# A change to a kernel

A Trainium2 kernel in raw Bass. Each change is traced through the code before it is run; then its result is given, and at the end why.

## The inputs

From the reference program:

~~~python
D_MODEL = 2048
BATCH = 1
SEQ = 256
DEPTH = 1
DEC_BATCH = 8
DEC_SEQ = 16
PAST_LEN = 256
CHUNK = 64
D_POOL = D_MODEL // 4
POOL_WINDOWS = (2, 4, 8, 16)
N_POOL_GROUPS = len(POOL_WINDOWS)
POOL_GROUP = D_POOL // N_POOL_GROUPS
POOL_HIST = max(POOL_WINDOWS) - 1
D_ATTN = D_MODEL - D_POOL
HEAD_DIM = 64
V_DIM = 2 * HEAD_DIM
N_HEADS = D_ATTN // V_DIM
ROT_DIM = HEAD_DIM // 4
ROPE_THETA = 500000.0
Q_BLOCK = 128
D_IN = D_POOL + 3 * D_ATTN
PEER_HEADS = 8
N_KEYS = 128
N_EXPERTS = N_KEYS * N_KEYS
D_KEY = 256
D_HALF = D_KEY // 2
PEER_TOPK = 16
PEER_BLOCK = 128
EPS = 1e-6
kernel_name = "hybrid_pool_diffattn_peer_stream_step"
_drawn_inputs = setup_inputs
def setup_inputs(seed: int = 0) -> dict:
    key = jax.random.key(seed)
    ks = jax.random.split(key, 24)
    f32 = jnp.float32
    nrm = lambda k, shp: jax.random.normal(k, shp, f32)
    return {
        "x_prompt": nrm(ks[0], (BATCH, SEQ, D_MODEL)),
        "x_sample": nrm(ks[1], (DEC_BATCH, DEC_SEQ, D_MODEL)),
        "cache_k": nrm(ks[2], (DEPTH, DEC_BATCH, PAST_LEN, N_HEADS, 2, HEAD_DIM)),
        "cache_v": nrm(ks[3], (DEPTH, DEC_BATCH, PAST_LEN, N_HEADS, V_DIM)),
        "state_pool": nrm(ks[4], (DEPTH, DEC_BATCH, POOL_HIST, D_POOL)),
        "norm1_g": 1.0 + 0.02 * nrm(ks[5], (DEPTH, D_MODEL)),
        "w_in": nrm(ks[6], (DEPTH, D_MODEL, D_IN)) * D_MODEL ** -0.5,
        "w_pool": nrm(ks[7], (DEPTH, N_POOL_GROUPS, POOL_GROUP, POOL_GROUP)) * POOL_GROUP ** -0.5,
        "pool_scale": 1.0 + 0.02 * nrm(ks[8], (DEPTH, D_POOL)),
        "q_norm_g": 1.0 + 0.02 * nrm(ks[9], (DEPTH, HEAD_DIM)),
        "k_norm_g": 1.0 + 0.02 * nrm(ks[10], (DEPTH, HEAD_DIM)),
        "lambda_q1": 0.1 * nrm(ks[11], (DEPTH, HEAD_DIM)),
        "lambda_k1": 0.1 * nrm(ks[12], (DEPTH, HEAD_DIM)),
        "lambda_q2": 0.1 * nrm(ks[13], (DEPTH, HEAD_DIM)),
        "lambda_k2": 0.1 * nrm(ks[14], (DEPTH, HEAD_DIM)),
        "subln_g": 1.0 + 0.02 * nrm(ks[15], (DEPTH, V_DIM)),
        "w_out": nrm(ks[16], (DEPTH, D_MODEL, D_MODEL)) * D_MODEL ** -0.5,
        "norm2_g": 1.0 + 0.02 * nrm(ks[17], (DEPTH, D_MODEL)),
        "w_pq": nrm(ks[18], (DEPTH, D_MODEL, PEER_HEADS * D_KEY)) * D_MODEL ** -0.5,
        "sub_keys": nrm(ks[19], (DEPTH, 2, N_KEYS, D_HALF)) * D_HALF ** -0.5,
        "u_tab": nrm(ks[20], (DEPTH, N_EXPERTS, D_MODEL)) * D_MODEL ** -0.5,
        "v_tab": nrm(ks[21], (DEPTH, N_EXPERTS, D_MODEL)) * PEER_HEADS ** -0.5,
    }
def setup_inputs(seed=0):
    import zlib
    import numpy as np
    out = dict(_drawn_inputs(seed))
    spreads = {}
    factors = {'pool_scale': 50.08, 'q_norm_g': 2.983, 'subln_g': 36.058, 'norm2_g': 19.117}
    for name, (base, spread) in spreads.items():
        noise = np.random.default_rng([zlib.crc32(name.encode()), seed]).standard_normal(out[name].shape)
        drawn = base * np.exp(spread * noise) if base else spread * noise
        out[name] = __import__('jax').numpy.asarray(drawn.astype(out[name].dtype))
    for name, factor in factors.items():
        out[name] = (out[name] * factor).astype(out[name].dtype)
    return out
~~~

## The kernel

This version passes the check below. Parts that the changes do not touch are left out, as marked.

~~~python
import math
from contextlib import ExitStack
import numpy as np
import concourse.bass as bass
from concourse import mybir
P = 128
D = 2048
KC = D // P
SEQ, DEC_B, DEC_S, PAST = 256, 8, 16, 256
NT = (SEQ + DEC_B * DEC_S) // P
T = NT * P
DPOOL, DATT, HEADS, HD, VD = 512, 1536, 12, 64, 128
# ... lines 13 to 19 left out
QS = HD ** -0.5
NEG = -3.0e38
W = 512
KQ = 4
# ... lines 24 to 35 left out
TU = SEQ
# ... lines 37 to 57 left out
C_ID, C_IOTA, C_ROPE, C_PM, C_SM, C_SEL, C_CV, C_INV = 0, 128, 256, 304, 368, 608, 736, 738
C_AD = C_INV + 64
C_END = C_AD + 6
# ... lines 61 to 84 left out
def hybrid_layer(nc, I, O):
# ... lines 86 to 89 left out
    with ctx:
# ... lines 91 to 94 left out
        def at(name, kb, shape, dt=F32):
            return nc.alloc_sbuf_tensor_at(name, shape, dt, offset=base + int(kb * KB))
        xTh = at("xT_hi", 0, [P, KC, T], F32R)
        xTl = at("xT_lo", 24, [P, KC, T], F32R)
# ... lines 99 to 101 left out
        cst = at("cst", 96, [P, C_END])
        m0 = 96 + (C_END * 4) / KB
        prm = at("prm", m0, [P, 512])
        MX, WK = 101.5, 149.5
# ... lines 106 to 114 left out
        ssx = prm[:, 140:143]
        rtx = prm[:, 144:147]
        rrx = prm[:, 148:151]
        ss48 = prm[:, 152:200]
        rt48 = prm[:, 200:248]
        rr48 = prm[:, 248:296]
        so16 = prm[:, 296:312]
        ro16 = prm[:, 312:328]
        rn16 = prm[:, 328:344]
        pst = prm[:, 344:364].rearrange("p (s c) -> p s c", s=2)
        sst = prm[:, 364:370]
# ... lines 126 to 136 stand in the diff
        vc = at("v_cache", WK + 26, [P, 2, 2, GW])
        oall = at("o_all", WK + 34, [P, 16, P])
        sq = at("qk_squares", WK + 42, [P, 6 * GW])
        kTc = at("kT_cache", WK + 42, [P, 2, HG, PAST])
# ... lines 141 to 154 left out
        dT = at("pool_d", 14.25, [P, 4, T])
        ptok = at("pool_tok", 0, [P, NT, W])
        hist = at("pool_hist", WK + 42, [P, W])
        wpl = at("w_pool", WK + 44, [P, 4, P])
        hh = at("h", WK, [P, NT, D])
        scores = at("scores", MX, [P, NT, D])
# ... lines 161 to 166 stand in the diff
        ti = at("top_index", WK + 51, [P, NT, 16, 16], U32)
        tf = at("top_index_f", WK + 54, [P, 16, 16])
        bv = at("best", WK + 55, [P, PH, 16])
        bi = at("best_index", WK + 40, [P, PH, 16], U32)
        bhl = at("best_hl", WK + 40.5, [P, 2, PH, 16], U32)
        bhf = at("best_hl_f", WK + 55.5, [P, 2, PH, 16])
# ... lines 173 to 176 left out
        aout = at("gelu_out", MX + 40, [P, 2, TU])
# ... lines 178 to 192 left out
        bank = [psum[:, i, :] for i in range(8)]
        pS = [psum[:, 1:3, 0:P], psum[:, 1:3, P:3 * P]]
        Gd = nc.dram_tensor("g_dense", (P, P, TD), F32, kind="Internal").ap()
        Ad = nc.dram_tensor("a_dense", (P, P, TU), F32, kind="Internal").ap()
        names = {}
        def sem(n):
            names[n] = ctx.enter_context(nc.semaphore(n))
            return names[n]
        S_const, small_in = sem("s_const"), sem("small_in")
        x_in = [sem(f"x_in{i}") for i in range(NT)]
# ... lines 203 to 210 stand in the diff
        kv_stored = sem("kv_stored")
        sT, sTe = sem("s_T"), sem("s_Te")
        p_tr, p_qkT, p_S, p_mx, p_exp, p_W, p_WT, p_WTe, p_o, p_oe = (sem("p_" + x) for x in "tr qkT S mx exp W WT WTe o oe".split())
        kc_in = [sem("k_cache_in0"), sem("k_cache_in1")]
        vc_in = [sem("v_cache_in0"), sem("v_cache_in1")]
        s_q, s_kt, s_kTe, s_S, s_mx, s_exp, s_M, s_w, s_we, s_o, s_oe = (sem("s_" + x) for x in "q kt kTe S mx exp M w we o oe".split())
        o_sq, o_ss, o_rt, o_n, o_t, o_hi, o_lo = (sem("o_" + x) for x in "sq ss rt n t hi lo".split())
        pl_in, pl_zero, pl_tr, pl_up, pl_d, pl_mm, pl_hi, pl_lo = (sem("pl_" + x) for x in "in zero tr up d mm hi lo".split())
        pool_out = sem("pool_out")
        h_in, h_done = sem("h_in"), sem("h_done")
        key_in, key_tr, key_ev, qT_rdy, qT_ev, sc_rdy, sc_ev = (sem(x) for x in "key_in key_tr key_ev qT_rdy qT_ev sc_rdy sc_ev".split())
        best_rdy, best_exp, rt_ready = (sem(x) for x in "best_rdy best_exp rt_ready".split())
        g_zero, g_scat = sem("g_zeroed"), sem("g_scattered")
        u_in = [sem(f"u_in{i}") for i in range(UR)]
        u_turn, u_hi_done, u_lo_done, u_used, gelu_done = (sem(x) for x in "u_turn u_hi u_lo u_used gelu_done".split())
        a_store = [sem("a_store0"), sem("a_store1")]
        ag_in = [sem("ag_in0"), sem("ag_in1")]
        v_in = [sem(f"v_in{i}") for i in range(VS)]
        row_in = [sem(f"row_in{i}") for i in range(NVB)]
        row_used = sem("row_used")
        urow_in = [sem(f"urow_in{i}") for i in range(NUB)]
        dot_done, dot_gelu = sem("dot_done"), sem("dot_gelu")
        w_mult, wh_done, wl_done, z_done, acc_done, y_done = (sem(x) for x in "w_mult wh_done wl_done z_done acc_done y_done".split())
        y_out = sem("y_out")
        pool_passed = sem("pool_passed")
        ident = cst[:, C_ID:C_ID + P]
# ... lines 237 to 247 left out
        def _(sp):
            def load(n, slot, parts, free):
                sp.wait_ge(free[0], free[1])
                for dst, src in parts:
                    sp.dma_start(dst, src).then_inc(raw_ready[slot], 16)
            def weight_step(n, slot, w, kq, cols):
                load(n, slot, [(raw[:, slot, k * W:(k + 1) * W], w[(kq * KQ + k) * P:(kq * KQ + k + 1) * P, cols])
# ... lines 255 to 260 stand in the diff
                weight_step(BASE_POOL + kq, kq % 2, I["w_in"][0], kq, ds(0, W))
            for nb in range(4):
                for i, kq in enumerate(W_OUT_ORDER):
                    weight_step(nb * 4 + (BASE_WOUT + i), i % 2, I["w_out"][0], kq, slice(nb * W, (nb + 1) * W))
            with sp.Fori(0, 4) as nb:
                for kq in range(4):
                    weight_step(nb * 4 + (BASE_WPQ + kq), kq % 2, I["w_pq"][0], kq, ds(nb * W, W))
            def u_load(m, slot):
                sp.dma_start(rawu[slot], u_v[:, ds(m, 1), :].rearrange("p o d -> p (o d)")).then_inc(u_in[slot], 16)
            def u_next(m, slot):
                sp.wait_ge(u_turn, m * 2 + (2 - 2 * UR))
                u_load(m, slot)
            def store_gelu(m, k):
                sp.wait_ge(gelu_done, m + 3)
                sp.dma_start(Ad[ds(m, 1), :, :].rearrange("o p x -> (o p) x"), aout[:, k, :]).then_inc(a_store[k], 16)
            sp.wait_ge(split_used, BASE_WPQ + 2)
            u_load(2, 2)
            u_load(3, 3)
            for m in range(2):
                sp.wait_ge(lo_done, BASE_U + m + 1)
# ... lines 281 to 299 left out
            sp.wait_ge(dot_done, DOTS)
            sp.wait_ge(g_scat, 16 * N_SCATTER)
            v_routes(0, 0)
            sp.wait_ge(u_turn, 2 * (P - 4) + 2)
            v_weights(2, 2)
            sp.wait_ge(u_turn, 2 * (P - 3) + 2)
# ... lines 306 to 309 left out
            sp.wait_ge(a_store[0], 16 * 64)
            sp.wait_ge(a_store[1], 16 * 64)
            with sp.Fori(1, P // VS) as it:
                for par in range(2):
                    sp.wait_ge(w_mult, it * 2 + (par - 1))
                    v_routes(it * 2 + par, par)
                    for q in range(2):
                        s = 2 * par + q
                        sp.wait_ge(lo_done, it * VS + (s + BASE_V - 1))
                        v_weights(it * VS + s, s)
            sp.wait_ge(row_used, SLOTS)
            sp.dma_start(y_rows[NT - 1], hh[:, NT - 1, :]).then_inc(y_out, 16)
            for t in range(NT - 1):
                for half in range(2):
                    sp.wait_ge(y_done, 4 * t + 2 * half + 2)
                    cols = slice(half * 2 * W, (half + 1) * 2 * W)
                    sp.dma_start(y_rows[t][:, cols], hh[:, t, cols]).then_inc(y_out, 16)
            sp.wait_ge(y_out, 16 * (1 + 2 * (NT - 1)))
            sp.wait_ge(kv_stored, NG * 96)
# ... lines 329 to 334 stand in the diff
            pool.dma_start(subg, I["subln_g"].rearrange("o c -> c o")).then_inc(small_in, 16)
            for m, nme in enumerate(("lambda_q1", "lambda_k1", "lambda_q2", "lambda_k2")):
                pool.dma_start(lin[:, m * HD:(m + 1) * HD], I[nme].broadcast_to([P, HD])).then_inc(small_in, 16)
# ... lines 338 to 344 stand in the diff
                    kv = I["cache_k"][0, b].rearrange("(c p) h m e -> p c (h m e)", p=P)
                    pool.dma_start(kc[:, b % 2, :, :], kv[:, :, ds(g * GW, GW)]).then_inc(kc_in[b % 2], 16)
                k_load(0)
                for b in range(DEC_B):
# ... lines 349 to 354 left out
                    if b == 1:
                        loop_wait(qk_ready, g * 2 + 2)
                        loop_wait(proj_free, g * 9 + (3 + 9))
# ... lines 358 to 366 left out
            pool.wait_ge(proj_free, 3 + 30)
            pool.dma_start(O["pool_prompt"][0, 0], ptok[P - HIST:P, 1, :]).then_inc(pool_out, 16)
            for b in range(DEC_B):
                pool.dma_start(O["pool_sample"][0, b], ptok[16 * b + 1:16 * b + 16, 2, :]).then_inc(pool_out, 16)
# ... lines 371 to 413 left out
            pool.wait_ge(u_used, P)
# ... lines 415 to 417 left out
        def _(act):
            A = nc.scalar.activation
            for one in (p_oe, s_kTe, s_exp, s_we, s_oe):
# ... lines 421 to 459 stand in the diff
            with act.Fori(0, NG) as g:
                def evac_block(blk, tiles=range(NT)):
# ... lines 462 to 468 stand in the diff
                    if s in (4, 8):
                        evac_block(m)
                        act.wait_ge(proj_free, g * 9 + (3 + 3 * m + 3))
                        A(sq[:, m * 3 * GW:(m + 1) * 3 * GW], qk[:, m, :, :].rearrange("p b c -> p (b c)"), ACT.Square).then_inc(q_sq, 1)
                    if s in (5, 9):
                        act.wait_ge(q_ss, g * 2 + (m + 1))
                        A(rt48[:, 24 * m:24 * m + 24], ss48[:, 24 * m:24 * m + 24], ACT.Sqrt, scale=1.0 / HD, bias=epsv).then_inc(q_rt, 1)
                def p_evac(h):
                    act.wait_ge(p_tr, g * 4 + (h + 1))
                    A(qkT[:, h % 2, :], bank[0][:, :], ACT.Copy).then_inc(p_qkT, 1)
                def p_exps(m):
# ... lines 480 to 482 left out
                    for c in range(2):
                        last = A(pP[:, qt, c, 0:nk], pS[qt][:, c, :], ACT.Exp,
                                 scale=QS, bias=pst[:, qt, 2 + c:3 + c], accum_out=pst[:, qt, 4 + c:5 + c])
                    last.then_inc(p_exp, 1)
                def p_wev(m):
                    nkt = m % 2 + 1
                    act.wait_ge(p_WT, g * 8 + (m + 2))
                    A(WTp[:, 0:nkt, :].rearrange("p a b -> p (a b)"), bank[3][:, 0:nkt * P], ACT.Copy).then_inc(p_WTe, 1)
                def p_oev(m):
                    act.wait_ge(p_o, g * 8 + (m + 1))
                    A(oall[:, m, :], bank[3][:, 0:P], ACT.Copy).then_inc(p_oe, 1)
# ... lines 494 to 508 left out
                for b in range(DEC_B):
                    act.wait_ge(s_mx, g * 8 + (b + 1))
                    act.wait_ge(s_w, g * 8 + (b + 1))
                    A(Ps[:, :], bank[6][:, 0:384], ACT.Exp, scale=QS, bias=sst[:, 1:2],
                      accum_out=sst[:, 2:3]).then_inc(s_exp, 1)
# ... lines 514 to 529 left out
                    A(oall[:, 8 + b, :], bank[7][:, 0:P], ACT.Copy).then_inc(s_oe, 1)
                act.wait_ge(s_oe, g * 8 + 9)
                act.wait_ge(p_oe, g * 8 + 9)
                A(sq[:, 0:D], oall[:, :, :].rearrange("p a b -> p (a b)"), ACT.Square).then_inc(o_sq, 1)
                act.wait_ge(o_ss, g + 1)
                A(ro16, so16, ACT.Sqrt, scale=1.0 / VD, bias=epsv).then_inc(o_rt, 1)
                split_hi(g * 12 + 15, 1)
                for i in range(4):
                    act.wait_ge(o_t, g * 4 + (i + 1))
                    if i < 2:
                        A(mixTh[:, ds(g * 4 + (4 + 2 * i), 2), 0:SEQ], bank[3 + i][:, :].rearrange("p (h t) -> p h t", h=2),
                          ACT.Copy, scale=subg).then_inc(o_hi, 1)
# ... lines 542 to 549 left out
            split_hi(BASE_WOUT, 0)
            act.wait_ge(o_lo, 13)
            act.wait_ge(kv_stored, NG * 96)
            act.dma_start(hist[0:DEC_B * HIST, :], I["state_pool"][0].rearrange("b j c -> (b j) c")).then_inc(pl_in, 16)
# ... lines 554 to 560 stand in the diff
            split_hi(BASE_WOUT + 1, 1)
            act.wait_ge(pl_zero, 1)
            for gg in range(4):
                act.wait_ge(pl_tr, gg + 1)
                A(ub[:, gg, 16:272], bank[3 + gg][:, 0:256], ACT.Copy)
                A(ub[:, gg, 272:528].rearrange("p (b s) -> p b s", b=8)[:, :, 16:32],
                  bank[3 + gg][:, 256:384].rearrange("p (b s) -> p b s", b=8), ACT.Copy).then_inc(pl_up, 1)
            act.wait_ge(pl_tr, 5)
            for gg in range(4):
                last = A(ub[:, gg, 272:528].rearrange("p (b s) -> p b s", b=8)[:, :, 1:16],
                         bank[7][:, gg * 120:(gg + 1) * 120].rearrange("p (b s) -> p b s", b=8), ACT.Copy)
            last.then_inc(pl_up, 1)
            split_hi(BASE_WOUT + 2, 0)
            split_hi(BASE_WOUT + 3, 1)
            for gg in range(4):
                act.wait_ge(pl_mm, gg + 1)
# ... lines 577 to 591 stand in the diff
                        act.wait_ge(qT_rdy, nb * 3 + sub + 1)
                    else:
                        act.wait_ge(split_used, BASE_WPQ + nb * 4 + 3 + 3)
# ... lines 595 to 600 stand in the diff
                    score_evac(s // 4 - 1)
            def u_hi(m, k):
                for g in range(2):
                    act.wait_ge(u_turn, 2 * m + g + 1)
                    if m >= 2:
# ... lines 606 to 615 stand in the diff
            for m in range(P):
                if m + 1 < P:
                    u_hi(m + 1, (m + 1) % 2)
                else:
                    act.wait_ge(dot_done, DOTS)
                    A(adot[:, :], adot[:, :], ACT.Gelu_apprx_tanh).then_inc(dot_gelu, 1)
                if m and tile_part(m - 1) and tile_part(m - 1)[1] == 6:
                    act.wait_ge(best_rdy, tile_part(m - 1)[0] + 1)
                    A(bv[:, :, :], bv[:, :, :], ACT.Exp).then_inc(best_exp, 1)
                gelu(m, m % 2)
            def v_hi(m, s, sets):
                act.wait_ge(v_in[s], sets * 16 + 16)
                A(vH[s], vraw[s], ACT.Copy).then_inc(hi_done, 1)
            def w_hi(j, par):
                act.wait_ge(w_mult, j + 1)
                A(wth[:, par, :, :], wt[:, par, :, :], ACT.Copy).then_inc(wh_done, 1)
# ... lines 632 to 645 left out
        def _(dve):
            V = nc.vector
            def drain():
                dve.drain()
            def refined_rsqrt(r, root, total, tmp, n):
                V.reciprocal(r, root)
                V.tensor_scalar(total, total, 1.0 / n, EPS, ALU.mult, ALU.add)
                drain()
                V.tensor_tensor(tmp, r, r, ALU.mult)
                drain()
                V.tensor_tensor(tmp, tmp, total, ALU.mult)
                drain()
                V.tensor_scalar(tmp, tmp, -0.5, 1.5, ALU.mult, ALU.add)
                drain()
                V.tensor_tensor(r, r, tmp, ALU.mult)
                drain()
            dve.sem_inc(o_lo, 1)
            dve.sem_inc(lo_done, 2)
            V.memset(epsv, EPS).then_inc(z_done, 1)
# ... lines 665 to 700 stand in the diff
            V.tensor_tensor(lin[:, 256:384].rearrange("p (m e) -> p m e", m=2), lv[:, :, 0, :], lv[:, :, 1, :], ALU.mult)
            drain()
            V.tensor_reduce(lamin[:, 0:2], lin[:, 256:384].rearrange("p (m e) -> p m e", m=2), AX.X, ALU.add).then_inc(lam_a, 1)
            dve.wait_ge(lam_b, 1)
            V.tensor_tensor(lamv, lame[:, 0:1], lame[:, 1:2], ALU.subtract)
            drain()
            V.tensor_scalar(lamv, lamv, LAM_INIT, None, ALU.add)
            drain()
            V.tensor_scalar(cvt, cst[:, C_CV + 1:C_CV + 2], lamv, None, ALU.mult)
            drain()
            V.tensor_tensor(cvec, cst[:, C_CV:C_CV + 1], cvt, ALU.subtract)
            drain()
            with dve.Fori(0, NG) as g:
                rope = cst[:, C_ROPE:C_PM].rearrange("p (t c e) -> p t c e", t=NT, c=2)
                tmp = sq[:, 0:4 * 192].rearrange("p (k t h e) -> p k t h e", k=4, t=NT, h=8)
                for s in range(SPLIT, 12):
# ... lines 717 to 723 left out
                    elif s in (6, 10):
# ... lines 725 to 728 left out
                        drain()
# ... lines 730 to 827 left out
            src, w = ub, 1
            dsts = [sA, sB, sA, sB]
            for g in range(4):
                lo_c = 2 * w - 1
                V.tensor_tensor(dsts[g][:, g:4, lo_c:UP], src[:, g:4, lo_c:UP], src[:, g:4, lo_c - w:UP - w], ALU.add)
                drain()
                src, w = dsts[g], 2 * w
# ... lines 835 to 837 left out
            for g in range(4):
# ... lines 839 to 846 left out
                drain()
                V.tensor_tensor(dT[:, g, 0:16], dT[:, g, 0:16], ub[:, g, 16:32], ALU.subtract).then_inc(pl_d, 1)
            split_lo(BASE_WOUT + 3, 1)
            for gg in range(4):
                dve.wait_ge(pl_hi, gg + 1)
                V.scalar_tensor_tensor(out=mixTl[:, gg, :], in0=bank[3 + gg][:, 0:T], scalar=pscale[:, gg:gg + 1],
                                       in1=mixTh[:, gg, :].bitcast(F32), op0=ALU.mult, op1=ALU.subtract).then_inc(pl_lo, 1)
            def add_residual(nb, tiles=range(NT)):
                for t in tiles:
                    wait_block(dve, t, 10 + nb, BASE_WOUT + 4 * nb + 3)
                    hs = hh[:, t, nb * W:(nb + 1) * W]
                    V.tensor_tensor(hs, bank[t][:, :], hs, ALU.add).then_inc(h_done, 1)
            dve.wait_ge(h_in, 48)
            for s in range(4, 16):
# ... lines 861 to 867 stand in the diff
                for t in range(NT):
                    for i in range(4 * nb, 4 * nb + 4):
                        k = slice(0, 8) if step < 3 else slice(8, 16)
                        one = scores[:, t, i * P:(i + 1) * P]
                        if step in (0, 3):
                            V.max(tv[:, t, i, k], one)
                        elif step in (1, 4):
                            V.max_index(ti[:, t, i, k], tv[:, t, i, k], one)
                        else:
                            V.match_replace(one, tv[:, t, i, 0:8], one, NEG)
# ... lines 878 to 891 stand in the diff
                                    ringH[:, k, cols].bitcast(F32), ALU.subtract).then_inc(u_lo_done, 1)
            tvh = tv[:, :, :, :].rearrange("p t (h c) k -> p t h c k", c=2)
            tfh = tf[:, :, :].rearrange("p (h c) k -> p h c k", c=2)
# ... lines 895 to 903 left out
            def routing_part(t, j):
# ... lines 905 to 928 left out
                else:
# ... lines 930 to 932 left out
                    drain()
                    V.reciprocal(bst[:, 1, :], bst[:, 0, :])
                    drain()
# ... lines 936 to 943 left out
                    drain()
                    V.tensor_scalar(routeU[:, t:t + 1, 2, :].rearrange("p o x -> p (o x)"), place, cst[:, C_AD + NT + t:C_AD + NT + t + 1],
                                    cst[:, C_AD + t:C_AD + t + 1], ALU.mult, ALU.add).then_inc(rt_ready, 1)
                drain()
            def dot(i):
                dve.wait_ge(urow_in[i % NUB], 16 * (i // NUB + 1))
                row = urow[i % NUB]
                V.tensor_tensor_reduce(row[:, :], row[:, :], xrow[:, :], 1.0, 0.0, ALU.mult, ALU.add, adot[:, i:i + 1]).then_inc(dot_done, 1)
            sweep(3 * N_SWEEPS - 1)
            dots = 0
            for m in range(P):
# ... lines 955 to 957 left out
                if tile_part(m):
                    n, j = tile_part(m)
                    routing_part(TILE_ORDER[n], j)
# ... lines 961 to 966 stand in the diff
            def w_lo(j):
                dve.wait_ge(wh_done, j + 1)
                V.tensor_tensor(wtl[:, j % 2, :, :], wt[:, j % 2, :, :], wth[:, j % 2, :, :].bitcast(F32), ALU.subtract).then_inc(wl_done, 1)
            def add_row(k):
                if k == 0:
                    dve.wait_ge(dot_gelu, 1)
                    V.tensor_tensor(wval[:, :], adot[:, :], route[:, NT - 1, 0, :], ALU.mult)
                    drain()
# ... lines 975 to 978 left out
                V.scalar_tensor_tensor(out=acc, in0=vrow[k % NVB][:, :], scalar=wval[:, k:k + 1], in1=acc,
                                       op0=ALU.mult, op1=ALU.add).then_inc(row_used, 1)
# ... lines 981 to 983 left out
            for m in range(P):
                dve.wait_ge(hi_done, BASE_V + m + 1)
                V.tensor_tensor(vL[m % VS], vraw[m % VS], vH[m % VS].bitcast(F32), ALU.subtract).then_inc(lo_done, 1)
# ... lines 987 to 1000 left out
        def _(pe):
            MM, TR = nc.tensor.matmul, nc.tensor.transpose
            for one in (p_WT, s_S, s_w):
                pe.sem_inc(one, 1)
            pe.sem_inc(split_used, 2)
# ... lines 1006 to 1028 stand in the diff
                if begin:
                    pe.wait_ge(*free(t))
# ... lines 1031 to 1036 stand in the diff
                    last.then_inc(split_used, 1)
                elif end:
                    last.then_inc(proj_ready, 1)
# ... lines 1040 to 1049 stand in the diff
                for s in range(AHEAD, 12):
                    for t in range(NT - 1 if s == 11 else NT):
                        w_in_tile(s, t)
                def p_trans(h):
# ... lines 1054 to 1155 left out
            def w_out_tile(i, t):
                nb, pos = divmod(i, 4)
# ... lines 1158 to 1175 left out
            for gg in range(4):
                pe.wait_ge(pl_d, gg + 1)
                MM(bank[3 + gg][:, 0:T], wpl[:, gg, :], dT[:, gg, :], start=True, stop=True).then_inc(pl_mm, 1)
            w_out_tile(2, 2)
            pe.wait_ge(pl_lo, 4)
# ... lines 1181 to 1194 stand in the diff
                    for sub in range(4):
# ... lines 1196 to 1217 stand in the diff
            def u_turns(n, it, slot, g):
                pe.wait_ge(u_in[slot], it * 16 + 16)
                pe.wait_ge(u_lo_done, n * 2 + (g - 1))
                for i in range(8):
                    b = 8 * g + i
                    last = TR(bank[2 + b // 4][:, b % 4 * P:(b % 4 + 1) * P], rawu[slot][:, b * P:(b + 1) * P], ident)
                last.then_inc(u_turn, 1)
            def u_step(m, it, q, turns=True):
                pe.wait_ge(gelu_done, m + 1)
                for b in range(KC):
                    if turns and b in (2, 8):
                        u_turns(m + 1, it + (q + 1) // UR, (q + 1) % UR, b // 8)
                    if b % 8 == 0:
                        pe.wait_ge(u_lo_done, m * 2 + (b // 8 + 1))
                    c = slice(b * P, (b + 1) * P)
                    k = q % 2
                    last = three(bank[k][:, 0:TU], ringH[:, k, c], ringL[:, k, c], xTh[:, b, 0:TU], xTl[:, b, 0:TU], b == 0, b == KC - 1)
                last.then_inc(u_used, 1)
            pe.wait_ge(sc_ev, 4 * NT)
# ... lines 1237 to 1294 left out
~~~

## The check

Each version is built for the chip and then run in the instruction-level simulator with its race detector on. The run must end, and the outputs must be finite and agree with the reference within bounds. A version can fail by a data race, a semaphore race, a deadlock, NaN or inf, wrong values, a read of memory that it has not written, or a refusal by the build. The simulator fills memory that was never written with NaN and refuses most reads of bytes that still belong to an earlier tile.

## Change 1, to the kernel above

~~~diff
--- before.py
+++ after.py
@@ -126,11 +126,12 @@
         lamin = prm[:, 370:374]
         epsv = prm[:, 374:375]
         nwt = prm[:, 376:424]
+        gT = prm[:, 440:472]
         lin = at("lambda_in", MX + 6, [P, 384])
         xin = at("x_tiles", WK, [P, NT, D])
         gbc = at("norm_gain", WK + 24, [P, D])
         junk = at("squares", WK + 32, [P, D])
-        xs = at("x_normed", WK + 40, [P, 2, D])
+        grow = at("gain_rows", WK + 40, [P, P])
         qk = at("qk", WK, [P, 2, NT, GW])
         vs = at("v_new", WK + 12, [P, NT, GW])
         kc = at("k_cache", WK + 18, [P, 2, 2, GW])
@@ -161,6 +162,9 @@
         qTk = at("qT_keys", WK + 32, [P, 4, T])
         keyT = at("keysT", WK + 38, [P, 2, P])
         keyr = at("keys_raw", WK + 39, [P, 2, P])
+        ones = at("ones", WK + 40, [P, P])
+        diag = at("root_diag", WK + 40.5, [P, 2, P])
+        rootB = at("roots", WK + 56.5, [P, SEQ])
         cand = at("cand", WK + 32, [P, PH, 256])
         eqb = at("eq", WK + 40, [P, PH, TOPK, TOPK])
         tv = at("top_values", WK + 48, [P, NT, 16, 16])
@@ -203,8 +207,9 @@
         g_in1, g_in2 = sem("gain1_in"), sem("gain2_in")
         raw_ready = [sem("raw_ready0"), sem("raw_ready1")]
         hi_done, lo_done, split_used = sem("hi_done"), sem("lo_done"), sem("split_used")
-        n_rt, xs_ready, tr_ready, tr_hi, tr_free = (sem(x) for x in ("n_rt", "xs_ready", "tr_ready", "tr_hi", "tr_free"))
-        n_sq = sem("n_sq")
+        n_sq, n_rt, n_ready, tr_ready, tr_hi, tr_free = (sem(x) for x in "n_sq n_rt n_ready tr_ready tr_hi tr_free".split())
+        gain_turn, gain_ev = sem("gain_turned"), sem("gain_ready")
+        dg_ready, root_bc, root_ev, u_scaled = (sem(x) for x in "dg_ready root_bc root_ev u_scaled".split())
         lam_a, lam_b, lam_c = sem("lam_sums"), sem("lam_exp"), sem("lam_ready")
         proj_ready, proj_free = sem("proj_ready"), sem("proj_free")
         q_sq, q_ss, q_rt, qk_ready = sem("q_sq"), sem("q_ss"), sem("q_rt"), sem("qk_ready")
@@ -255,6 +260,8 @@
                                for k in range(KQ)], (lo_done, n + 1))
             with sp.Fori(0, NG) as g:
                 for s in range(12):
+                    if s == 1:
+                        sp.wait_ge(x_in[NT - 1], 16)
                     blk, kq = divmod(s, 4)
                     weight_step(g * 12 + s, s % 2, I["w_in"][0], kq, ds(g * GW + DPOOL + blk * DATT, W))
             for kq in range(4):
@@ -329,6 +336,9 @@
             sp.wait_ge(pool_out, 16 * 9)
         @block.gpsimd
         def _(pool):
+            xp = [I["x_prompt"][0, 0:P, :], I["x_prompt"][0, P:2 * P, :], I["x_sample"].rearrange("b s d -> (b s) d")]
+            for t in range(NT):
+                pool.dma_start(xin[:, t, :], xp[t]).then_inc(x_in[t], 16)
             for m, nme in enumerate(("q_norm_g", "k_norm_g")):
                 pool.dma_start(gqk[:, m, :], I[nme].broadcast_to([P, HD])).then_inc(small_in, 16)
             pool.dma_start(pscale, I["pool_scale"][0].rearrange("(g c) -> c g", c=P)).then_inc(small_in, 16)
@@ -338,7 +348,8 @@
             def loop_wait(sem, value, signal=pool_passed):
                 pool.wait_ge(sem, value)
                 pool.sem_inc(signal, 1)
-            pool.wait_ge(tr_free, 12)
+            pool.wait_ge(tr_free, KC)
+            pool.wait_ge(n_sq, NT)
             with pool.Fori(0, NG) as g:
                 def k_load(b):
                     loop_wait(s_kt, g * 8 + (b + 1))
@@ -421,39 +432,35 @@
                 act.sem_inc(one, 1)
             act.sem_inc(gelu_done, 2)
             xp = [I["x_prompt"][0, 0:P, :], I["x_prompt"][0, P:2 * P, :], I["x_sample"].rearrange("b s d -> (b s) d")]
-            act.dma_start(xin[:, 0, :], xp[0]).then_inc(x_in[0], 16)
             act.dma_start(cst[:, :], I["cst"]).then_inc(S_const, 16)
-            act.dma_start(gbc[:, :], I["norm1_g"].broadcast_to([P, D])).then_inc(g_in1, 16)
-            for t in range(1, NT):
-                act.dma_start(xin[:, t, :], xp[t]).then_inc(x_in[t], 16)
+            act.dma_start(grow[0:KC, :], I["norm1_g"].rearrange("o (k c) -> (o k) c", c=P)).then_inc(g_in1, 16)
+            act.dma_start(grow[KC:2 * KC, :], I["norm2_g"].rearrange("o (k c) -> (o k) c", c=P)).then_inc(g_in1, 16)
             def split_hi(n, slot, src=None):
                 if src is None:
                     act.wait_ge(raw_ready[slot], n * 32 + (64 - 32 * (slot % 2)))
                 act.wait_ge(split_used, n + 1)
                 A(ringH[:, slot, :], raw[:, slot, :], ACT.Copy).then_inc(hi_done, 1)
-            def norm_part(p, src, ready):
-                def root(t):
-                    act.wait_ge(*ready(t))
-                    A(junk[:, :], src[:, t, :], ACT.Square, accum_out=ssx[:, t:t + 1]).then_inc(n_sq, 1)
-                    act.wait_ge(n_sq, p * 3 + t + 1)
-                    A(rtx[:, t:t + 1], ssx[:, t:t + 1], ACT.Sqrt, scale=1.0 / D, bias=epsv).then_inc(n_rt, 1)
-                def hi(t):
-                    for q in range(4):
-                        n = p * 12 + t * 4 + q
-                        act.wait_ge(tr_ready, n + 1)
-                        A(xTh[:, 4 * q:4 * q + 4, t * P:(t + 1) * P],
-                          bank[3 + q][:, :].rearrange("p (k t) -> p k t", k=4), ACT.Copy).then_inc(tr_hi, 1)
-                root(0)
-                root(1)
-                root(2)
-                hi(0)
-                hi(1)
-                hi(2)
-            act.wait_ge(S_const, 16)
+            def x_hi(p, k):
+                act.wait_ge(tr_ready, p * KC + k + 1)
+                A(xTh[:, k, :], bank[4 + k % 4][:, 0:T], ACT.Copy, scale=gT[:, p * KC + k:p * KC + k + 1]).then_inc(tr_hi, 1)
+            def square(p, t, src):
+                A(junk[:, :], src[:, t, :], ACT.Square, accum_out=ssx[:, t:t + 1]).then_inc(n_sq, 1)
+                act.wait_ge(n_sq, p * NT + t + 1)
+            def roots():
+                A(rtx, ssx, ACT.Sqrt, scale=1.0 / D, bias=epsv).then_inc(n_rt, 1)
             act.wait_ge(z_done, 1)
-            norm_part(0, xin, lambda t: (x_in[t], 16))
+            split_hi(0, 0)
+            act.wait_ge(gain_turn, 1)
+            A(gT, bank[3][:, 0:2 * KC], ACT.Copy).then_inc(gain_ev, 1)
+            act.wait_ge(gain_ev, 1)
             for s in range(SPLIT):
-                split_hi(s, s % 2)
+                if s:
+                    split_hi(s, s % 2)
+                for k in range(4 * s, 4 * s + 4):
+                    x_hi(0, k)
+                if s < NT:
+                    square(0, s, xin)
+            roots()
             act.wait_ge(small_in, 16 * 8)
             act.wait_ge(lam_a, 1)
             A(lame, lamin[:, 0:2], ACT.Exp).then_inc(lam_b, 1)
@@ -462,7 +469,8 @@
                     dst = qk[:, blk, :, :] if blk < 2 else vs[:, :, :]
                     for t in tiles:
                         wait_block(act, t, g * 3 + blk, g * 12 + (4 * blk + 3))
-                        A(dst[:, t, :], bank[t][:, :], ACT.Copy).then_inc(proj_free, 1)
+                        act.wait_ge(n_ready, 1)
+                        A(dst[:, t, :], bank[t][:, :], ACT.Copy, scale=rrx[:, t:t + 1]).then_inc(proj_free, 1)
                 for s in range(SPLIT, 12):
                     split_hi(g * 12 + s, s % 2)
                     m = s // 4 - 1
@@ -554,7 +562,7 @@
             act.dma_start(wpl[:, :, :], I["w_pool"][0].rearrange("g c d -> c g d")).then_inc(pl_in, 16)
             for t in range(NT):
                 wait_block(act, t, 9, BASE_POOL + 3)
-                A(ptok[:, t, :], bank[t][:, :], ACT.Copy).then_inc(proj_free, 1)
+                A(ptok[:, t, :], bank[t][:, :], ACT.Copy, scale=rrx[:, t:t + 1]).then_inc(proj_free, 1)
             for t in range(NT):
                 act.dma_start(hh[:, t, :], xp[t]).then_inc(h_in, 16)
             act.dma_start(gbc[:, :], I["norm2_g"].broadcast_to([P, D])).then_inc(g_in2, 16)
@@ -577,15 +585,15 @@
                 A(mixTh[:, gg, :], bank[3 + gg][:, 0:T], ACT.Copy, scale=pscale[:, gg:gg + 1]).then_inc(pl_hi, 1)
             for s in range(4, 16):
                 split_hi(BASE_WOUT + s, s % 2)
-            act.wait_ge(pool_out, 16 * 9)
-            norm_part(1, hh, lambda t: (h_done, 10 + t))
-            act.dma_start(keyr[:, :, :], I["sub_keys"][0].rearrange("c k d -> k c d")).then_inc(key_in, 16)
-            act.wait_ge(key_tr, 1)
-            A(keyT[:, :, :].rearrange("p c k -> p (c k)"), bank[7][:, 0:256], ACT.Copy).then_inc(key_ev, 1)
+                if s in (6, 10, 14):
+                    act.wait_ge(pool_out, 16 * 9)
+                    for k in range(s - 6, s - 2):
+                        x_hi(1, k)
             def score_evac(nb):
                 for t in range(NT):
                     act.wait_ge(sc_rdy, nb * 3 + t + 1)
-                    A(scores[:, t, nb * W:(nb + 1) * W], bank[4 + t][:, :], ACT.Copy).then_inc(sc_ev, 1)
+                    act.wait_ge(n_ready, 2)
+                    A(scores[:, t, nb * W:(nb + 1) * W], bank[4 + t][:, :], ACT.Copy, scale=rrx[:, t:t + 1]).then_inc(sc_ev, 1)
             def q_evac(nb):
                 for sub in range(4):
                     if sub < 3:
@@ -595,6 +603,22 @@
                     A(qTk[:, sub, :], bank[sub][:, 0:T], ACT.Copy).then_inc(qT_ev, 1)
             for s in range(16):
                 split_hi(BASE_WPQ + s, s % 2)
+                if s == 0:
+                    act.dma_start(keyr[:, :, :], I["sub_keys"][0].rearrange("c k d -> k c d")).then_inc(key_in, 16)
+                    for t in range(NT):
+                        act.wait_ge(h_done, 10 + t)
+                        square(1, t, hh)
+                    roots()
+                if s == 1:
+                    for k in range(12, KC):
+                        x_hi(1, k)
+                if s == 3:
+                    act.wait_ge(key_tr, 1)
+                    A(keyT[:, :, :].rearrange("p c k -> p (c k)"), bank[7][:, 0:256], ACT.Copy).then_inc(key_ev, 1)
+                if s == 4:
+                    act.wait_ge(root_bc, 1)
+                    act.wait_ge(g_zero, 16 * (P // 8))
+                    A(rootB[:, :], bank[7][:, 256:512], ACT.Copy).then_inc(root_ev, 1)
                 if s % 4 == 0 and s:
                     q_evac(s // 4 - 1)
                 if s % 4 == 1 and s > 1:
@@ -606,10 +630,8 @@
                         act.wait_ge(u_used, m - 1)
                     A(ringH[:, k, g * 2 * W:(g + 1) * 2 * W], psum[:, 2 + 2 * g:4 + 2 * g, :], ACT.Copy).then_inc(u_hi_done, 1)
             def gelu(m, k):
-                act.wait_ge(u_used, m + 1)
-                if m >= 2:
-                    act.wait_ge(a_store[k], 16 * (m // 2))
-                A(aout[:, k, :], bank[k][:, 0:TU], ACT.Gelu_apprx_tanh).then_inc(gelu_done, 1)
+                act.wait_ge(u_scaled, m + 1)
+                A(aout[:, k, :], aout[:, k, :], ACT.Gelu_apprx_tanh).then_inc(gelu_done, 1)
             q_evac(3)
             score_evac(3)
             u_hi(0, 0)
@@ -665,36 +687,22 @@
             def split_lo(n, slot):
                 dve.wait_ge(hi_done, n + 1)
                 V.tensor_tensor(ringL[:, slot, :], raw[:, slot, :], ringH[:, slot, :].bitcast(F32), ALU.subtract).then_inc(lo_done, 1)
-            def norm_part(p, src, gain, before=lambda t: None):
-                def scaled(t):
-                    dve.wait_ge(n_rt, p * 3 + t + 1)
-                    refined_rsqrt(rrx[:, t:t + 1], rtx[:, t:t + 1], ssx[:, t:t + 1], nwt[:, 0:1], D)
-                    if t == 0:
-                        dve.wait_ge(*gain)
-                    if t == 2:
-                        dve.wait_ge(tr_ready, p * 12 + 4)
-                    V.scalar_tensor_tensor(out=xs[:, t % 2, :], in0=src[:, t, :], scalar=rrx[:, t:t + 1], in1=gbc[:, :],
-                                           op0=ALU.mult, op1=ALU.mult).then_inc(xs_ready, 1)
-                def lo(t):
-                    for q in range(4):
-                        n = p * 12 + t * 4 + q
-                        dve.wait_ge(tr_hi, n + 1)
-                        V.tensor_tensor(xTl[:, 4 * q:4 * q + 4, t * P:(t + 1) * P],
-                                        bank[3 + q][:, :].rearrange("p (k t) -> p k t", k=4),
-                                        xTh[:, 4 * q:4 * q + 4, t * P:(t + 1) * P].bitcast(F32), ALU.subtract).then_inc(tr_free, 1)
-                before(0)
-                scaled(0)
-                before(1)
-                before(2)
-                scaled(1)
-                lo(0)
-                scaled(2)
-                lo(1)
-                lo(2)
-            norm_part(0, xin, (g_in1, 16))
-            dve.wait_ge(tr_free, 12)
+            def x_lo(p, k):
+                dve.wait_ge(tr_hi, p * KC + k + 1)
+                V.scalar_tensor_tensor(out=xTl[:, k, :], in0=bank[4 + k % 4][:, 0:T], scalar=gT[:, p * KC + k:p * KC + k + 1],
+                                       in1=xTh[:, k, :].bitcast(F32), op0=ALU.mult, op1=ALU.subtract).then_inc(tr_free, 1)
+            def row_roots(p):
+                dve.wait_ge(n_rt, p + 1)
+                refined_rsqrt(rrx, rtx, ssx, nwt[:, 0:NT], D)
+                dve.drain().then_inc(n_ready, 1)
+            split_lo(0, 0)
+            dve.wait_ge(gain_ev, 1)
             for s in range(SPLIT):
-                split_lo(s, s % 2)
+                if s:
+                    split_lo(s, s % 2)
+                for k in range(4 * s, 4 * s + 4):
+                    x_lo(0, k)
+            row_roots(0)
             dve.wait_ge(S_const, 16)
             dve.wait_ge(small_in, 16 * 8)
             lv = lin[:, 0:4 * HD].rearrange("p (m c e) -> p m c e", m=2, c=2)
@@ -861,7 +869,9 @@
                 split_lo(BASE_WOUT + s, s % 2)
                 if s % 4 == 0:
                     add_residual(s // 4 - 1)
-            norm_part(1, hh, (g_in2, 16), lambda t: add_residual(3, (t,)))
+                if s in (6, 10, 14):
+                    for k in range(s - 6, s - 2):
+                        x_lo(1, k)
             def sweep(n):
                 nb, step = divmod(n, N_SWEEPS)
                 dve.wait_ge(sc_ev, 3 * nb + 3)
@@ -878,14 +888,34 @@
                 drain()
             for s in range(16):
                 split_lo(BASE_WPQ + s, s % 2)
+                if s == 0:
+                    add_residual(3)
+                    V.memset(ones[:, :], 1.0)
+                if s == 1:
+                    for k in range(12, KC):
+                        x_lo(1, k)
+                    row_roots(1)
+                    for t in range(2):
+                        last = V.tensor_scalar(diag[:, t, :], ident, rrx[:, t:t + 1], None, ALU.mult)
+                    last.then_inc(dg_ready, 1)
                 if s == 2:
+                    dve.wait_ge(g_in2, 16)
                     V.scalar_tensor_tensor(out=xrow[:, :], in0=hh[:, NT - 1, :], scalar=rrx[:, NT - 1:NT], in1=gbc[:, :],
                                            op0=ALU.mult, op1=ALU.mult)
                     drain()
                 for n in SWEEPS_AT.get(s, ()):
                     sweep(n)
+            def scaled(m, k):
+                dve.wait_ge(u_used, m + 1)
+                if m >= 2:
+                    dve.wait_ge(a_store[k], 16 * (m // 2))
+                if m == 0:
+                    dve.wait_ge(root_ev, 1)
+                V.tensor_tensor(aout[:, k, :], bank[k][:, 0:TU], rootB[:, :], ALU.mult).then_inc(u_scaled, 1)
             def u_lo(m, k):
                 for g in range(2):
+                    if g == 1 and m >= 2:
+                        scaled(m - 2, k)
                     cols = slice(g * 2 * W, (g + 1) * 2 * W)
                     dve.wait_ge(u_hi_done, 2 * m + g + 1)
                     V.tensor_tensor(ringL[:, k, cols], psum[:, 2 + 2 * g:4 + 2 * g, :].rearrange("p b x -> p (b x)"),
@@ -961,6 +991,8 @@
                 while dots < dots_after(m):
                     dot(dots)
                     dots += 1
+            scaled(P - 2, 0)
+            scaled(P - 1, 1)
             def w_product(j):
                 dve.wait_ge(ag_in[j % 2], 32 * (j // 2 + 1))
                 V.tensor_tensor(wt[:, j % 2, :, :], at_[:, j % 2, :, :], gt[:, j % 2, :, :], ALU.mult).then_inc(w_mult, 1)
@@ -1006,23 +1038,19 @@
             pe.sem_inc(s_o, 2)
             pe.sem_inc(s_kt, 2)
             pe.wait_ge(S_const, 16)
-            def norm_part(p):
+            def x_turn(p, k, t):
+                src = xin if p == 0 else hh
+                return TR(bank[4 + k % 4][:, t * P:(t + 1) * P], src[:, t, k * P:(k + 1) * P], ident)
+            def next_turn(p, k):
+                pe.wait_ge(tr_free, p * KC + k - 3)
                 for t in range(NT):
-                    pe.wait_ge(xs_ready, p * 3 + t + 1)
-                    for q in range(4):
-                        n = p * 12 + t * 4 + q
-                        if n >= 4:
-                            pe.wait_ge(tr_free, n - 3)
-                        for i in range(4):
-                            k = 4 * q + i
-                            last = TR(bank[3 + q][:, i * P:(i + 1) * P], xs[:, t % 2, k * P:(k + 1) * P], ident)
-                        last.then_inc(tr_ready, 1)
-                pe.wait_ge(tr_free, p * 12 + 12)
+                    last = x_turn(p, k, t)
+                last.then_inc(tr_ready, 1)
             def three(out, h1, l1, h2, l2, first, last):
                 MM(out, h1, h2, start=first, stop=False)
                 MM(out, h1, l2, start=False, stop=False)
                 return MM(out, l1, h2, start=False, stop=last)
-            def weight_tile(n, slot, kq, t, xh, xl, free, order=(0, 1, 2, 3)):
+            def weight_tile(n, slot, kq, t, xh, xl, free, order=(0, 1, 2, 3), turned=None):
                 if t == 0:
                     pe.wait_ge(lo_done, n + 3)
                 begin, end = kq == order[0], kq == order[3]
@@ -1031,6 +1059,8 @@
                 for k in range(KQ):
                     c = slice(k * W, (k + 1) * W)
                     ts = slice(t * P, (t + 1) * P)
+                    if turned is not None and t == 0:
+                        pe.wait_ge(tr_free, turned + k + 1)
                     last = three(bank[t][:, :], xh[:, kq * KQ + k, ts], xl[:, kq * KQ + k, ts],
                                  ringH[:, slot, c], ringL[:, slot, c], begin and k == 0, end and k == KQ - 1)
                 if t == NT - 1:
@@ -1040,10 +1070,21 @@
             def weight_step(n, slot, kq, xh, xl, free):
                 for t in range(NT):
                     weight_tile(n, slot, kq, t, xh, xl, free)
-            norm_part(0)
+            pe.wait_ge(g_in1, 32)
+            TR(bank[3][:, 0:2 * KC], grow[0:2 * KC, :], cst[0:2 * KC, C_ID:C_ID + 2 * KC]).then_inc(gain_turn, 1)
+            for t in range(NT):
+                pe.wait_ge(x_in[t], 16)
+                for k in range(4):
+                    last = x_turn(0, k, t)
+                    if t == NT - 1:
+                        last.then_inc(tr_ready, 1)
             pe.sem_inc(proj_free, 3)
             for s in range(AHEAD):
-                weight_step(s, s % 2, s, xTh, xTl, lambda t: (proj_free, t + 1))
+                for t in range(NT):
+                    weight_tile(s, s % 2, s, t, xTh, xTl, lambda t: (proj_free, t + 1), turned=4 * s)
+                    for k in range(4 * s + 4 + 2 * t, 4 * s + 6 + 2 * t) if t < 2 else ():
+                        next_turn(0, k)
+            pe.wait_ge(tr_free, KC)
             with pe.Fori(0, NG) as g:
                 def w_in_tile(s, t):
                     weight_tile(g * 12 + s, s % 2, s % 4, t, xTh, xTl, lambda t: (proj_free, g * 9 + (s // 4 * 3 + t + 1)))
@@ -1181,14 +1222,13 @@
             for i in range(3, 16):
                 for t in range(NT):
                     w_out_tile(i, t)
-            norm_part(1)
-            pe.wait_ge(key_in, 16)
-            for c in range(2):
-                last = TR(bank[7][:, c * P:(c + 1) * P], keyr[:, c, :], ident)
-            last.then_inc(key_tr, 1)
-            pe.wait_ge(key_ev, 1)
+                if i in (5, 9, 13):
+                    pe.wait_ge(h_done, (i - 5) // 4 * NT + NT)
+                    for k in range(i - 5, i - 1):
+                        next_turn(1, k)
             def key_scores(nb):
                 pe.wait_ge(qT_ev, nb * 4 + 4)
+                pe.wait_ge(key_ev, 1)
                 if nb:
                     pe.wait_ge(sc_ev, nb * 3)
                 for t in range(NT):
@@ -1196,22 +1236,40 @@
                         last = MM(bank[4 + t][:, sub * P:(sub + 1) * P], qTk[:, sub, t * P:(t + 1) * P], keyT[:, sub % 2, :],
                                   start=True, stop=True)
                     last.then_inc(sc_rdy, 1)
-            pe.wait_ge(h_done, 12)
             for nb in range(4):
                 for kq in range(4):
                     n = BASE_WPQ + nb * 4 + kq
                     pe.wait_ge(lo_done, n + 3)
-                    for sub in range(4):
+                    if nb == 0:
+                        pe.wait_ge(tr_free, KC + KQ * kq + KQ)
+                    subs = (3, 0, 1, 2) if nb == 0 and kq == 0 else (0, 1, 2, 3)
+                    for sub in subs:
                         if kq == 0 and nb:
                             pe.wait_ge(qT_ev, (nb - 1) * 4 + sub + 1)
+                        elif kq == 0 and sub < NT:
+                            pe.wait_ge(h_done, 10 + sub)
                         for k in range(KQ):
                             c = slice(k * W + sub * P, k * W + (sub + 1) * P)
                             last = three(bank[sub][:, 0:T], ringH[:, kq % 2, c], ringL[:, kq % 2, c],
                                          xTh[:, kq * KQ + k, :], xTl[:, kq * KQ + k, :], kq == 0 and k == 0, kq == 3 and k == KQ - 1)
-                        if sub == 3:
+                        if sub == subs[3]:
                             last.then_inc(split_used, 1)
                         elif kq == 3:
                             last.then_inc(qT_rdy, 1)
+                    if nb == 0 and kq == 0:
+                        for k in range(12, KC):
+                            next_turn(1, k)
+                    if nb == 0 and kq == 1:
+                        pe.wait_ge(key_in, 16)
+                        pe.wait_ge(tr_free, 2 * KC)
+                        for c in range(2):
+                            last = TR(bank[7][:, c * P:(c + 1) * P], keyr[:, c, :], ident)
+                        last.then_inc(key_tr, 1)
+                    if nb == 0 and kq == 2:
+                        pe.wait_ge(dg_ready, 1)
+                        for t in range(2):
+                            last = MM(bank[7][:, 256 + t * P:256 + (t + 1) * P], ones[:, :], diag[:, t, :], start=True, stop=True)
+                        last.then_inc(root_bc, 1)
                     if kq == 0 and nb:
                         key_scores(nb - 1)
             key_scores(3)
~~~

### Trace

1. Hunks, in order.
- Buffers: `xs` goes. `gT` = prm 440:472, `grow` at WK+40, `ones` WK+40, `diag` WK+40.5 and `rootB` WK+56.5 arrive. `junk` stays at WK+32.
- Semaphores: `xs_ready` goes; `n_ready`, `gain_turn`, `gain_ev`, `dg_ready`, `root_bc`, `root_ev`, `u_scaled` arrive.
- SP: a wait on `x_in[2]` at s=1.
- Pool: loads `xin`; waits `tr_free` 16 and `n_sq` 3.
- ACT: gain rows, `x_hi`, `square`, `roots`, `scale=rrx` on the evacuations; in the w_pq loop, the key DMA, squares, `keyT` and `rootB`; `gelu` now in place on `aout`.
- DVE: `x_lo`, `row_roots`, `ones`, `diag`, `scaled` inside `u_lo`.
- PE: the gain transpose, raw x transposes in banks 4 to 7, `tr_free` waits, reordered `subs`, root broadcast in bank 7.

2. Gain. `g_in1` receives 16+16, and PE waits 32. `grow[0:32]` with `cst[0:32, 0:32]` transposes into bank 3, columns 0:32. ACT copies to `gT`, increments `gain_ev` and waits on it; DVE waits `gain_ev` 1. All 32 source partitions were written. The TR sits on PE before any later bank 3 write, and those come long after `gain_ev`. Closed.

3. First x transposes. k=0..3 use banks 4..7 with 384 columns, 1536 bytes, inside one bank. `tr_ready` rises at t=2 for k=0..3, giving 4. ACT `x_hi(0,0)` waits 1, DVE `x_lo(0,0)` waits `tr_hi` 1, and `next_turn(0,4)` waits `tr_free` 1, so bank 4 is free. Middle: k=8 waits 5, the release of k=4. Last: k=15 waits 12, the release of k=11. `next_turn` at s gives 4s+4..4s+7. This stays within 15 only if AHEAD is 3; that constant is left out, and 3 makes the counts meet `tr_free` 16 exactly. No finding.

4. Could the first steps block? Raw slot 0 is split first (`split_hi(0,0)` needs `split_used` 1, preset 2). PE step 0 needs `lo_done` 3 (preset 2 plus `split_lo(0,0)`) and `tr_free` 1..4. `split_hi(2,0)` needs `split_used` 3, from PE step 0. No cycle. SP at s=1 waits for DMAs that Pool issued at its start with no wait, so that closes as well.

5. Does the cache load overwrite `xin`? `kc` begins at WK+18 and `xin` ends at WK+24. Pool waits `tr_free` 16 (all transposes read) and `n_sq` 3 (all squares read). `vc` at WK+26..34 overlaps `junk`; the same `n_sq` wait covers it.

6. Row roots. ACT `roots()` follows the wait on `n_sq` 3. DVE waits `n_rt` 1, refines three columns and increments `n_ready` on a drain. ACT evacuations wait `n_ready` 1. The second `row_roots(1)` rewrites `rrx` after `x_lo(1,15)`, which follows the ptok evacuations on ACT through `tr_hi`. Closed.

7. Second x transposes. At i=5 PE waits `h_done` 3, which covers columns 0:512, read by k=0..3. At i=9 it waits 6, at i=13 it waits 9. k=0 waits `tr_free` 13, already met; the older bank 4 readers closed with `pl_lo` 4. ACT waits `pool_out` 144 before overwriting `ptok` at 0. k=12..15 follow `h_done` 12, since sub 2 waits 10+2. Closed.

8. The ACT w_pq loop at s=0 issues:
`act.dma_start(keyr[:, :, :], ...).then_inc(key_in, 16)`, then for t=0..2 `square(1, t, hh)`, which runs `A(junk[:, :], src[:, t, :], ACT.Square, ...)`.
`keyr` is [P,2,128] fp32, 1 KiB, at WK+39..WK+40. `junk` is [P,2048] fp32, 8 KiB, at WK+32..WK+40. The last KiB of `junk` is exactly `keyr`.
Is there a wait between them? `square` is preceded only by `act.wait_ge(h_done, 10 + t)`, which DVE residual adds raise. `key_in` is awaited only by PE, `pe.wait_ge(key_in, 16)` after kq=1. Being issued from ACT does not order the DMA's data with ACT's later instruction: the Trainium skill's DMA page makes the completion semaphore the ordering that a kernel author has. So a DMA write and an ACT write of the same bytes are unordered on every schedule. The removed code ran all of `norm_part(1, ...)` before the key DMA; the move put the DMA in front. Even if the DMA lands early, the squares replace the keys.

9. Neighbours there. `ones` and `diag` (WK+40..41.5) lie past `junk`. `diag` is made with two `tensor_scalar` ops after `row_roots`' drain, and the increment is on the second; DVE is strict FIFO. PE waits `dg_ready`. Bank 7 columns 256:512 do not meet `keyT`'s 0:256, yet they share the bank: does PE write while ACT copies `keyT`? At kq=2 PE waits only `dg_ready` 1 and `lo_done` n+3, n=BASE_WPQ+2. That value is `split_lo(BASE_WPQ+2)`, needing ACT's `split_hi` for s=2, which precedes ACT's s=3 `keyT` copy. Nothing printed keeps the kq=2 broadcast apart from that copy: `key_ev` is awaited only in `key_scores`. A second possible bank 7 conflict.

10. The u pipeline. ACT runs `u_hi(0,0)`, then for m=0 `u_hi(1,1)` and `gelu(0,0)`, which now waits `u_scaled` 1. `scaled(0, ...)` is called only in `u_lo(2, ...)` at g=1, after g=0 has waited `u_hi_done` 2*2+0+1 = 5. `u_hi(0)` and `u_hi(1)` give 4; the fifth comes from `u_hi(2)`, which ACT issues at m=1, behind `gelu(0)`. ACT waits on DVE and DVE on ACT. The lines choosing when DVE calls `u_lo` are left out, but no call point gets past that g=0 wait. The trailing `scaled(P - 2, 0)` comes later still. This is a cycle, met in the expert sweep.

11. `rootB` occupies WK+56.5..57.5, just after `bhf` (WK+55.5..56.5), so they do not overlap. `scaled` waits `root_ev` at m=0. `aout` reuse waits `a_store`. These close.

12. Ranking. Step 8 is certain and is met at the start of the w_pq phase, before the expert sweep where step 10 hangs. Step 9's bank conflict comes after step 8. The race detector should report the `keyr` DMA against the `junk` square first; the hang would take its place only if a cycle were found before execution reached that phase. The forecast is a data race.

Verdict before the run: it fails with a data race (chance of passing: 2 in 100).

### Result

The version failed with a data race.

~~~text
RaceCondition: Single-core race (core 0)
WRITE(squares_61) without proper synchronization with prior op WRITE(keys_raw_91) that updates key_in to 16, but this WRITE only waited on key_in >= 0. The prior op is SDMA packets on HWDGE queue of Activation (qActDynamicHW) engines 0,1,2,3,4,5,6,7,8,9,10,11,12,13,14,15 (#9 on engine 0).
Prior Instruction I-3465 : ACT DMACopy out=[dt.float32@keys_raw_91_set:[[256, 128], [128, 2], [1, 128]]] in=[dt.float32@in_sub_keys_set:[[128, 128], [16384, 2], [1, 128]]] queue=qActDynamicHW mode=Copy oob_is_err=True cce_op=AluOpType.bypass single_packet=False ant_dge_precooked=True  update:S[key_in]+=16
Current Instruction I-3467 : ACT Activation wait:S[h_done]>=10 out=[dt.float32@squares_61_set:[[2048, 128], [1, 2048]], dt.float32@prm_55_set+140:[[512, 128], [1, 1]]] in=[dt.float32@h_87_set:[[6144, 128], [1, 2048]], 0, 1, 0] func=ActivationFunctionType.Square  update:S[n_sq]++1
~~~

## Trying a fix

Step 8 found it: I-3465 is the keys_raw_91 DMA, I-3467 the first `square(1, t, hh)` on squares_61, whose wait names `h_done` only. The squares must finish before that DMA is issued. Steps 9 and 10 name two more faults, a bank 7 overlap and a cycle through `u_scaled`.

~~~diff
--- before.py
+++ after.py
@@ -605,8 +605,8 @@
                 split_hi(BASE_WPQ + s, s % 2)
                 if s == 0:
-                    act.dma_start(keyr[:, :, :], I["sub_keys"][0].rearrange("c k d -> k c d")).then_inc(key_in, 16)
                     for t in range(NT):
                         act.wait_ge(h_done, 10 + t)
                         square(1, t, hh)
+                    act.dma_start(keyr[:, :, :], I["sub_keys"][0].rearrange("c k d -> k c d")).then_inc(key_in, 16)
                     roots()
                 if s == 1:
@@ -915,10 +915,10 @@
             def u_lo(m, k):
                 for g in range(2):
-                    if g == 1 and m >= 2:
-                        scaled(m - 2, k)
                     cols = slice(g * 2 * W, (g + 1) * 2 * W)
                     dve.wait_ge(u_hi_done, 2 * m + g + 1)
                     V.tensor_tensor(ringL[:, k, cols], psum[:, 2 + 2 * g:4 + 2 * g, :].rearrange("p b x -> p (b x)"),
                                     ringH[:, k, cols].bitcast(F32), ALU.subtract).then_inc(u_lo_done, 1)
+                if 0 < m < P - 1:
+                    scaled(m - 1, (m - 1) % 2)
             tvh = tv[:, :, :, :].rearrange("p t (h c) k -> p t h c k", c=2)
             tfh = tf[:, :, :].rearrange("p (h c) k -> p h c k", c=2)
@@ -1268,4 +1268,5 @@
                     if nb == 0 and kq == 2:
                         pe.wait_ge(dg_ready, 1)
+                        pe.wait_ge(key_ev, 1)
                         for t in range(2):
                             last = MM(bank[7][:, 256 + t * P:256 + (t + 1) * P], ones[:, :], diag[:, t, :], start=True, stop=True)
~~~

The last `n_sq` wait now precedes the key DMA, and `key_ev` precedes the broadcast. `scaled(m - 1)` now follows `u_lo(m)`, needing only `u_used` m and earlier stores, so `gelu(0)` can release `u_hi(2)`. Counts still total P: 126 calls in `u_lo` and two trailing. The remaining risk is left-out lines: the routing part that waits for `best_exp`, the order of SP's stores, and buffers that may overlap `ones`, `diag` or `rootB`. Chance of passing: 70 in 100.

The patched version passed the check.

The run confirms a passing check with all three repairs together; none was tested alone, and the patched version was not run on a chip. It cures the race. "must finish before that DMA" is too strong: a `keyr` outside `junk` would also do. "needing only" omits `root_ev` for `scaled(0, ...)`. The key load gives up its overlap with the squares, and DVE now waits for `u_used` m before its later work in the loop.

## Why change 1 failed

The Trainium skill's DMA page gives the rule: only the full completion semaphore shows that a DMA's data has landed. Before the change, `norm_part(1, hh, ...)` ran before the key load was issued.

For the cycle, a wait must not stand ahead of work that its own release needs. Before the change `gelu(0, 0)` waited `u_used` 1 from PE, which did not depend on DVE reaching `u_lo(2, ...)`. For bank 7, the Trainium skill's PSUM page forbids two engines on one bank and quadrant at once, even at disjoint columns. The old key path waited `key_ev` right after the transposes, and no root broadcast existed.

A chip could be harmed too: the load is unordered with three full-width Squares. If it lands before the last of them, squares replace sub-keys, `keyT` is wrong and so is the routing. The outcome on a chip is not run.

The trace in hindsight. The forecast was right, and step 8 decided it. Step 9's "only" is inexact: at kq=2 PE also waits `tr_free` 28, but its wait for 32 after kq=1 already covers that, so the finding stands. Step 3 rests on the left-out AHEAD, and on the left-out SPLIT for the sixteen `x_hi` and `x_lo` calls. Its "only if AHEAD is 3" is inexact: a smaller value also stays within 15, but then `tr_free` never reaches 16. Step 11 rests on the left-out PH. The failing run settles step 8 only. Step 9's bank 7 conflict and step 10's cycle follow from printed lines, but no run shows either alone. The patched version has neither: `pe.wait_ge(key_ev, 1)` stands before the broadcast, and `scaled(0, ...)` follows `u_lo(1, ...)`, which needs only the four `u_hi_done` increments that ACT gives before `gelu(0, 0)`.

To carry over. When a change moves a DMA ahead of compute that used to precede it, compare the byte range of its destination with every range that the compute reads or writes between the DMA's issue and the last use of the loaded data, even when the same engine issues both. Where the ranges meet, order the accesses or place the buffers apart.
